# Matmul order and accumulation flags in the mLSTM and neighbourhood-attention scores, and merged GLA decay-factor subtractions

A Trainium2 kernel in Tile, reviewed for correctness before it was run.

## The reference

~~~python
import jax, jax.numpy as jnp
from jax import lax
import numpy as np
D_MODEL = 1024
BATCH = 1
SEQ = 256
DEPTH = 4
CTX_LEN = 256
GRID_W = 64
N_MIXERS = 3
EPS = 1e-6
A_HEADS = 8
A_DK = 64
A_DV = 128
A_QK = A_HEADS * A_DK
A_V = A_HEADS * A_DV
A_IN = 2 * A_QK + 2 * A_V + 4 * A_HEADS
A_CHUNK = 128
A_CONV = 3
A_FORGET_BIAS = 3.0
B_HEADS = 4
B_DK = D_MODEL // 2 // B_HEADS
B_DV = D_MODEL // B_HEADS
B_QK = B_HEADS * B_DK
B_V = B_HEADS * B_DV
B_RANK = 16
B_TAU = 16.0
B_IN = 2 * B_QK + 2 * B_V + 2 * B_RANK
B_CHUNK = 64
C_HEADS = 16
C_DH = D_MODEL // C_HEADS
C_WIN_ROWS = 8
C_WIN_COLS = 16
C_QBLOCK = 16
C_KSPAN = C_QBLOCK + C_WIN_COLS
FFN_DIM = 2816
FFN_CONV = 3
N_A = (DEPTH + 2) // 3
N_B = (DEPTH + 1) // 3
N_C = DEPTH // 3
kernel_name = "hybrid_mlstm_gla_natten_dit"
def rmsnorm(x, g):
    x32 = x.astype(jnp.float32)
    y = x32 * lax.rsqrt(jnp.mean(x32 * x32, axis=-1, keepdims=True) + EPS)
    return (y * g.astype(jnp.float32)).astype(x.dtype)
def dwconv3(x, w, b):
    xp = jnp.pad(x, ((0, 0), (1, 1), (0, 0)))
    return xp[:, :-2] * w[0] + xp[:, 1:-1] * w[1] + xp[:, 2:] * w[2] + b
def to_heads(x, h):
    b, t, _ = x.shape
    return x.reshape(b, t, h, -1).transpose(0, 2, 1, 3)
def from_heads(x):
    b, h, t, d = x.shape
    return x.transpose(0, 2, 1, 3).reshape(b, t, h * d)
def chunk_seq(x, L):
    b, h, t = x.shape[:3]
    x = x.reshape(b, h, t // L, L, *x.shape[3:])
    return jnp.moveaxis(x, 2, 0)
def unchunk(x):
    x = jnp.moveaxis(x, 0, 2)
    return x.reshape(x.shape[0], x.shape[1], -1, *x.shape[4:])
def mlstm_scan(q, k, v, ig, lf, state):
    L = A_CHUNK
    causal = jnp.tril(jnp.ones((L, L), bool))
    def step(carry, inp):
        C, n, m = carry
        qc, kc, vc, ic, fc = inp
        g = jnp.cumsum(fc, axis=-1)
        logD = jnp.where(causal, g[..., :, None] - g[..., None, :] + ic[..., None, :], -jnp.inf)
        m_inter = g + m[..., None]
        m_row = jnp.maximum(jnp.max(logD, axis=-1), m_inter)
        S = jnp.einsum('bhjd,bhsd->bhjs', qc, kc) * jnp.exp(logD - m_row[..., None])
        inter = jnp.exp(m_inter - m_row)
        num = jnp.einsum('bhjs,bhse->bhje', S, vc) + inter[..., None] * jnp.einsum('bhjd,bhde->bhje', qc, C)
        den = jnp.sum(S, axis=-1) + inter * jnp.einsum('bhjd,bhd->bhj', qc, n)
        h = num / jnp.maximum(jnp.abs(den), jnp.exp(-m_row))[..., None]
        gL = g[..., -1]
        logw = gL[..., None] - g + ic
        m_new = jnp.maximum(gL + m, jnp.max(logw, axis=-1))
        w = jnp.exp(logw - m_new[..., None])
        decay = jnp.exp(gL + m - m_new)
        C_new = decay[..., None, None] * C + jnp.einsum('bhs,bhsd,bhse->bhde', w, kc, vc)
        n_new = decay[..., None] * n + jnp.einsum('bhs,bhsd->bhd', w, kc)
        return (C_new, n_new, m_new), h
    xs = tuple(chunk_seq(t, L) for t in (q, k, v, ig, lf))
    state, h = lax.scan(step, state, xs)
    return unchunk(h), state
def gla_scan(q, k, v, g, S):
    L = B_CHUNK
    causal = jnp.tril(jnp.ones((L, L), bool))[..., None]
    def step(S, inp):
        qc, kc, vc, gc = inp
        G = jnp.cumsum(gc, axis=2)
        Dm = jnp.exp(jnp.where(causal, G[:, :, :, None, :] - G[:, :, None, :, :], -jnp.inf))
        A = jnp.einsum('bhjd,bhsd,bhjsd->bhjs', qc, kc, Dm)
        o = jnp.einsum('bhjs,bhse->bhje', A, vc) + jnp.einsum('bhjd,bhde->bhje', qc * jnp.exp(G), S)
        GL = G[:, :, -1]
        S_new = jnp.exp(GL)[..., None] * S + jnp.einsum('bhsd,bhse->bhde', kc * jnp.exp(GL[:, :, None] - G), vc)
        return S_new, o
    xs = tuple(chunk_seq(t, L) for t in (q, k, v, g))
    S, o = lax.scan(step, S, xs)
    return unchunk(o), S
def bidir_scan(scan_fn, ctx_f, lat_f, ctx_b, lat_b, state0):
    rev = lambda xs: tuple(jnp.flip(t, 2) for t in xs)
    hc_f, st = scan_fn(*ctx_f, state0)
    hl_f, _ = scan_fn(*lat_f, st)
    hc_b, st = scan_fn(*rev(ctx_b), state0)
    hl_b, _ = scan_fn(*rev(lat_b), st)
    return hc_f + jnp.flip(hc_b, 2), hl_f + jnp.flip(hl_b, 2)
def mixer_mlstm(h_ctx, h_lat, w_in, b_gate, conv_w, conv_b, w_out, ctx_out):
    def project(h):
        p = h @ w_in
        qk, v, o, gates = jnp.split(p, [2 * A_QK, 2 * A_QK + A_V, 2 * A_QK + 2 * A_V], axis=-1)
        qk = jax.nn.silu(dwconv3(qk, conv_w, conv_b))
        q, k = jnp.split(qk, 2, axis=-1)
        q = to_heads(q, A_HEADS).astype(jnp.float32) * (A_DK ** -0.5)
        k = to_heads(k, A_HEADS).astype(jnp.float32)
        v = to_heads(v, A_HEADS).astype(jnp.float32)
        b, t, _ = gates.shape
        g = (gates + b_gate).astype(jnp.float32).reshape(b, t, 4, A_HEADS).transpose(2, 0, 3, 1)
        fwd = (q, k, v, g[0], jax.nn.log_sigmoid(g[1]))
        bwd = (q, k, v, g[2], jax.nn.log_sigmoid(g[3]))
        return fwd, bwd, o
    cf, cb, o_c = project(h_ctx)
    lf, lb, o_l = project(h_lat)
    bn = h_lat.shape[0]
    state0 = (jnp.zeros((bn, A_HEADS, A_DK, A_DV), jnp.float32),
              jnp.zeros((bn, A_HEADS, A_DK), jnp.float32),
              jnp.zeros((bn, A_HEADS), jnp.float32))
    hc, hl = bidir_scan(mlstm_scan, cf, lf, cb, lb, state0)
    def out(hh, o):
        return (from_heads(hh).astype(o.dtype) * jax.nn.sigmoid(o)) @ w_out
    return (out(hc, o_c) if ctx_out else None), out(hl, o_l)
def mixer_gla(h_ctx, h_lat, w_in, w_a2, b_a, norm_g, w_out, ctx_out):
    def project(h):
        p = h @ w_in
        q, k, v, r, a = jnp.split(p, [B_QK, 2 * B_QK, 2 * B_QK + B_V, 2 * B_QK + 2 * B_V], axis=-1)
        q = to_heads(q, B_HEADS).astype(jnp.float32) * (B_DK ** -0.5)
        k = to_heads(k, B_HEADS).astype(jnp.float32)
        v = to_heads(v, B_HEADS).astype(jnp.float32)
        a = a.astype(jnp.float32)
        def decay(d):
            z = a[..., d * B_RANK:(d + 1) * B_RANK] @ w_a2[d].astype(jnp.float32) + b_a[d].astype(jnp.float32)
            return to_heads(jax.nn.log_sigmoid(z) / B_TAU, B_HEADS)
        return (q, k, v, decay(0)), (q, k, v, decay(1)), r
    cf, cb, r_c = project(h_ctx)
    lf, lb, r_l = project(h_lat)
    bn = h_lat.shape[0]
    state0 = jnp.zeros((bn, B_HEADS, B_DK, B_DV), jnp.float32)
    oc, ol = bidir_scan(gla_scan, cf, lf, cb, lb, state0)
    def out(oo, r):
        oo = oo * lax.rsqrt(jnp.mean(oo * oo, axis=-1, keepdims=True) + EPS) * norm_g.astype(jnp.float32)
        return (from_heads(oo).astype(r.dtype) * jax.nn.silu(r)) @ w_out
    return (out(oc, r_c) if ctx_out else None), out(ol, r_l)
def mixer_na(h_ctx, h_lat, w_in, rpb, w_out, ctx_out):
    bn, T, _ = h_lat.shape
    rows = T // GRID_W
    kr = min(C_WIN_ROWS, rows)
    scale = C_DH ** -0.5
    q_l, k_l, v_l = [t.reshape(bn, T, C_HEADS, C_DH) for t in jnp.split(h_lat @ w_in, 3, axis=-1)]
    q_c, k_c, v_c = [t.reshape(bn, -1, C_HEADS, C_DH) for t in jnp.split(h_ctx @ w_in, 3, axis=-1)]
    q_l = q_l * scale
    q_c = q_c * scale
    n_cb = GRID_W // C_QBLOCK
    col_q = np.arange(GRID_W).reshape(n_cb, C_QBLOCK)
    k_start = np.clip(np.arange(n_cb) * C_QBLOCK - C_WIN_COLS // 2, 0, GRID_W - C_KSPAN)
    col_k = k_start[:, None] + np.arange(C_KSPAN)
    c_start = np.clip(col_q - C_WIN_COLS // 2, 0, GRID_W - C_WIN_COLS)
    col_valid = (col_k[:, None, :] >= c_start[:, :, None]) & (col_k[:, None, :] < c_start[:, :, None] + C_WIN_COLS)
    dc = np.clip(col_k[:, None, :] - col_q[:, :, None] + C_WIN_COLS - 1, 0, 2 * C_WIN_COLS - 2)
    q_g = q_l.reshape(bn, rows, n_cb, C_QBLOCK, C_HEADS, C_DH)
    k_cols = k_l.reshape(bn, rows, GRID_W, C_HEADS, C_DH)[:, :, col_k]
    v_cols = v_l.reshape(bn, rows, GRID_W, C_HEADS, C_DH)[:, :, col_k]
    n_loc = kr * C_KSPAN
    def row_fn(r):
        rs = jnp.clip(r - kr // 2, 0, rows - kr)
        qr = lax.dynamic_index_in_dim(q_g, r, axis=1, keepdims=False)
        kw = lax.dynamic_slice_in_dim(k_cols, rs, kr, axis=1)
        vw = lax.dynamic_slice_in_dim(v_cols, rs, kr, axis=1)
        s_loc = jnp.einsum('bnqhd,brnkhd->bhnqrk', qr, kw).astype(jnp.float32)
        dr = rs + jnp.arange(kr) - r + (C_WIN_ROWS - 1)
        bias = rpb[:, dr[None, None, :, None], dc[:, :, None, :]].astype(jnp.float32)
        s_loc = jnp.where(col_valid[:, :, None, :], s_loc + bias, -jnp.inf)
        s_ctx = jnp.einsum('bnqhd,bjhd->bhnqj', qr, k_c).astype(jnp.float32)
        s = jnp.concatenate([s_loc.reshape(bn, C_HEADS, n_cb, C_QBLOCK, n_loc), s_ctx], axis=-1)
        p = jax.nn.softmax(s, axis=-1).astype(vw.dtype)
        p_loc = p[..., :n_loc].reshape(bn, C_HEADS, n_cb, C_QBLOCK, kr, C_KSPAN)
        o = (jnp.einsum('bhnqrk,brnkhd->bnqhd', p_loc, vw)
             + jnp.einsum('bhnqj,bjhd->bnqhd', p[..., n_loc:], v_c))
        return o.reshape(bn, GRID_W, C_HEADS, C_DH)
    o = lax.map(row_fn, jnp.arange(rows))
    y_lat = jnp.moveaxis(o, 0, 1).reshape(bn, T, D_MODEL) @ w_out
    y_ctx = None
    if ctx_out:
        s = jnp.einsum('bihd,bjhd->bhij', q_c, k_c).astype(jnp.float32)
        p = jax.nn.softmax(s, axis=-1).astype(v_c.dtype)
        y_ctx = jnp.einsum('bhij,bjhd->bihd', p, v_c).reshape(bn, -1, D_MODEL) @ w_out
    return y_ctx, y_lat
def conv_ffn(h, w_up, conv_w, conv_b, w_down):
    u = dwconv3(h @ w_up, conv_w, conv_b)
    a, g = jnp.split(u, 2, axis=-1)
    return (jax.nn.silu(g) * a) @ w_down
def setup_inputs(seed: int = 0) -> dict:
    key = jax.random.key(seed)
    ks = jax.random.split(key, 32)
    D = D_MODEL
    nrm = lambda k, shape, s: jax.random.normal(k, shape, jnp.float32) * s
    forget_off = jnp.tile(jnp.repeat(jnp.array([0.0, A_FORGET_BIAS], jnp.float32), A_HEADS), 2)
    return {
        "x": nrm(ks[0], (BATCH, SEQ, D), 1.0),
        "c": nrm(ks[1], (BATCH, D), 1.0),
        "ctx": nrm(ks[2], (BATCH, CTX_LEN, D), 1.0),
        "c_ctx": nrm(ks[3], (D,), 1.0),
        "w_ada": nrm(ks[4], (DEPTH, D, 6 * D), 0.5 * D ** -0.5),
        "b_ada": nrm(ks[5], (DEPTH, 6 * D), 0.02),
        "norm_mix": 1.0 + nrm(ks[6], (DEPTH, D), 0.02),
        "norm_ffn": 1.0 + nrm(ks[7], (DEPTH, D), 0.02),
        "w_up": nrm(ks[8], (DEPTH, D, 2 * FFN_DIM), D ** -0.5),
        "ffn_conv_w": nrm(ks[9], (DEPTH, FFN_CONV, 2 * FFN_DIM), FFN_CONV ** -0.5),
        "ffn_conv_b": nrm(ks[10], (DEPTH, 2 * FFN_DIM), 0.02),
        "w_down": nrm(ks[11], (DEPTH, FFN_DIM, D), FFN_DIM ** -0.5),
        "a_w_in": nrm(ks[12], (N_A, D, A_IN), D ** -0.5),
        "a_b_gate": nrm(ks[13], (N_A, 4 * A_HEADS), 0.1) + forget_off,
        "a_conv_w": nrm(ks[14], (N_A, A_CONV, 2 * A_QK), A_CONV ** -0.5),
        "a_conv_b": nrm(ks[15], (N_A, 2 * A_QK), 0.02),
        "a_w_out": nrm(ks[16], (N_A, A_V, D), A_V ** -0.5),
        "b_w_in": nrm(ks[17], (N_B, D, B_IN), D ** -0.5),
        "b_w_a2": nrm(ks[18], (N_B, 2, B_RANK, B_QK), B_RANK ** -0.5),
        "b_b_a": nrm(ks[19], (N_B, 2, B_QK), 0.1),
        "b_norm": 1.0 + nrm(ks[20], (N_B, B_DV), 0.02),
        "b_w_out": nrm(ks[21], (N_B, B_V, D), B_V ** -0.5),
        "c_w_in": nrm(ks[22], (N_C, D, 3 * D), D ** -0.5),
        "c_rpb": nrm(ks[23], (N_C, C_HEADS, 2 * C_WIN_ROWS - 1, 2 * C_WIN_COLS - 1), 0.1),
        "c_w_out": nrm(ks[24], (N_C, D, D), D ** -0.5),
        "norm_final": 1.0 + nrm(ks[25], (D,), 0.02),
    }
def reference(x, c, ctx, c_ctx, w_ada, b_ada, norm_mix, norm_ffn, w_up, ffn_conv_w, ffn_conv_b, w_down,
              a_w_in, a_b_gate, a_conv_w, a_conv_b, a_w_out,
              b_w_in, b_w_a2, b_b_a, b_norm, b_w_out,
              c_w_in, c_rpb, c_w_out, norm_final):
    x_lat, x_ctx = x, ctx
    s_lat = jax.nn.silu(c)
    s_ctx = jax.nn.silu(c_ctx)
    for i in range(DEPTH):
        last = i == DEPTH - 1
        m_lat = (s_lat @ w_ada[i] + b_ada[i])[:, None, :]
        m_ctx = s_ctx @ w_ada[i] + b_ada[i]
        sh1, sc1, g1, sh2, sc2, g2 = jnp.split(m_lat, 6, axis=-1)
        csh1, csc1, cg1, csh2, csc2, cg2 = jnp.split(m_ctx, 6, axis=-1)
        h_lat = rmsnorm(x_lat, norm_mix[i]) * (1.0 + sc1) + sh1
        h_ctx = rmsnorm(x_ctx, norm_mix[i]) * (1.0 + csc1) + csh1
        kind, j = i % N_MIXERS, i // N_MIXERS
        if kind == 0:
            y_ctx, y_lat = mixer_mlstm(h_ctx, h_lat, a_w_in[j], a_b_gate[j], a_conv_w[j], a_conv_b[j], a_w_out[j], not last)
        elif kind == 1:
            y_ctx, y_lat = mixer_gla(h_ctx, h_lat, b_w_in[j], b_w_a2[j], b_b_a[j], b_norm[j], b_w_out[j], not last)
        else:
            y_ctx, y_lat = mixer_na(h_ctx, h_lat, c_w_in[j], c_rpb[j], c_w_out[j], not last)
        x_lat = x_lat + g1 * y_lat
        h_lat = rmsnorm(x_lat, norm_ffn[i]) * (1.0 + sc2) + sh2
        x_lat = x_lat + g2 * conv_ffn(h_lat, w_up[i], ffn_conv_w[i], ffn_conv_b[i], w_down[i])
        if not last:
            x_ctx = x_ctx + cg1 * y_ctx
            h_ctx = rmsnorm(x_ctx, norm_ffn[i]) * (1.0 + csc2) + csh2
            x_ctx = x_ctx + cg2 * conv_ffn(h_ctx, w_up[i], ffn_conv_w[i], ffn_conv_b[i], w_down[i])
    return rmsnorm(x_lat, norm_final)
_drawn_inputs = setup_inputs
def setup_inputs(seed=0):
    import zlib
    import numpy as np
    out = dict(_drawn_inputs(seed))
    spreads = {}
    factors = {'norm_mix': 3.85,
     'norm_ffn': 4.448,
     'ffn_conv_b': 4.699,
     'a_conv_b': 10.843,
     'b_b_a': 5.017,
     'b_norm': 8.0,
     'c_rpb': 36.396,
     'norm_final': 8.069}
    for name, (base, spread) in spreads.items():
        noise = np.random.default_rng([zlib.crc32(name.encode()), seed]).standard_normal(out[name].shape)
        drawn = base * np.exp(spread * noise) if base else spread * noise
        out[name] = __import__('jax').numpy.asarray(drawn.astype(out[name].dtype))
    for name, factor in factors.items():
        out[name] = (out[name] * factor).astype(out[name].dtype)
    return out
~~~

## The kernel before

This version passed the check below.

Parts that the change does not touch are left out, as marked.

~~~python
import math
from contextlib import ExitStack
import concourse.bass as bass
import concourse.tile as tile
from concourse import mybir
from concourse.masks import make_identity
from concourse._compat import with_exitstack
F32 = mybir.dt.float32
F32R = mybir.dt.float32r
U8 = mybir.dt.uint8
AF = mybir.ActivationFunctionType
ALU = mybir.AluOpType
AX = mybir.AxisListType
PSUM = bass.MemoryType.PSUM
P = 128
D = 1024
KT = D // P
SEG = 256
T = 2 * SEG
DEPTH = 4
EPS = 1e-6
FF = 2816
FT = FF // P
GROUPS = [(0, 7), (7, 14), (14, 22)]
NEG = -1e30
LEVELS = [1, 2, 4, 8, 16, 32, 64]
Y_RING = 6
ADA_RING = 4
FFN_SLOTS = 4
FFN_RAWS = (2, 2, 2, 4)
MLSTM_V_RATE = (2 / 16, 5 / 16)
NA_V_RATE = 4 / 16
GLA_V_RATE = 0.4
GLA_RATE = 1.4
GLA_AHEAD = 3
GLA_REST = ((0,), (1,), (2,), (3,), (4,), (5,), (6,), (), (7,), ())
ADA_FROM, ADA_TO = 7, 3
ADA_MOST = 2
ADA_GAPS = (2, 1)
ADA_PAIR = 0.8
ADA0_ROOM = (0, 2, 1, 1, 1, 1, 1, 1, 1, 1, 2)
LAT_TAGS = ("s", "av", "av", "av")
V_TAGS = ("mm", "mm", "av", "av")
NORM_AT = 3
NORM_AT_LAT = 6
BEHIND = (4, 2)
ALL = slice(0, T)
SEGS = (slice(0, SEG), slice(SEG, T))
OFF_F = [{j: 128 * j for j in range(4)}, {j: 512 + 128 * (j - 1) for j in range(1, 4)},
         {2: 896, 3: 1024}, {3: 1152}]
OFF_B = [{0: 0, 2: 128, 3: 256}, {j: 384 + 128 * j for j in range(4)},
         {2: 896}, {2: 1024, 3: 1152}]
DW = 1280
# ... lines 54 to 180 left out
def backbone(ctx, tc, a, probe=None, depth=DEPTH):
    nc = tc.nc
    V, S, G, PE = nc.vector, nc.scalar, nc.gpsimd, nc.tensor
    cp = ctx.enter_context(tc.tile_pool(name="const", bufs=1))
    wraw = ctx.enter_context(tc.tile_pool(name="wraw", bufs=1))
    wsp = ctx.enter_context(tc.tile_pool(name="wsp", bufs=1))
    act = ctx.enter_context(tc.tile_pool(name="act", bufs=1))
    tmp = ctx.enter_context(tc.tile_pool(name="tmp", bufs=1))
    psp = ctx.enter_context(tc.tile_pool(name="psp", bufs=1, space=PSUM))
    def psum(tag, name):
        return psp.tile([P, 512], F32, tag=tag, name=name, bufs={"mm": 2, "s": 3, "av": 3}[tag])
    st = Stream(nc)
    def add_slots(pool, n, phase):
        for k in range(n):
            def make(k=k):
                return [pool.tile([P, 1024], F32R, tag=f"w{part}{k}", name="w" + part) for part in ("hi", "lo")]
            st.slots.append((make, phase))
    add_slots(wsp, 4, None)
    def add_raws(pool, n, phase):
        for k in range(n):
            st.raws.append((lambda k=k: pool.tile([P, 1024], F32, tag=f"raw{k}", name="raw"), phase))
# ... lines 202 to 206 left out
    st.rings["y"] = (Y_RING, lambda: act.tile([P, 1024], F32, tag="y", name="yraw", bufs=8))
    ident = cp.tile([P, P], F32, name="ident")
    make_identity(nc, ident)
    ones = cp.tile([P, P], F32, name="ones")
    V.memset(ones, 1.0)
    onesr = ones[:, 0:1].to_broadcast([P, SEG])
    epsc = cp.tile([P, 1], F32, name="epsc")
    V.memset(epsc, EPS)
    def load(name, shape, dt=F32):
        t = cp.tile([P] + list(shape), dt, name=name)
        return t
    x = act.tile([P, KT, T], F32, name="x")
# ... lines 219 to 232 left out
    msk = cp.tile([P, 7, P], U8, name="gmsk")
# ... lines 234 to 240 left out
    def ada_step(q, kt):
        def body(r0, r1):
# ... lines 243 to 249 left out
            if kt == KT - 1:
                sb = tmp.tile([P, 512], F32, tag="ua", name="adasb", bufs=2)
# ... lines 252 to 264 left out
    def new_mods(i):
        if mods[i] is None:
            mods[i] = cp.tile([P, 3, 2, 16], F32, tag="mod", name="mod", bufs=2)
            amul[i] = cp.tile([P, 2, 2, KT], F32, tag="amul", name="amul", bufs=2)
# ... lines 269 to 279 left out
    ada_cols = {}
    def ada_vectors(i, hf, first):
        if first:
            ada_cols[i] = st.cols()
# ... lines 284 to 338 left out
    def new_y(k):
        y[k] = act.tile([P, 2, T], F32R, tag="y", name="y", bufs=8)
# ... lines 341 to 343 left out
    def square(ot, seg, first, last, later=None):
        src = x[:, ot, SEGS[seg]]
        if first:
            sqacc[seg] = tmp.tile([P, SEG], F32, tag="sqacc", name="sqacc", bufs=2)
            S.activation(sqacc[seg], src, AF.Square)
            return
        t = tmp.tile([P, SEG], F32, tag="ns", name="sq", bufs=5)
# ... lines 351 to 377 left out
    def norm_rs(seg):
# ... lines 379 to 381 left out
        t = tmp.tile([P, SEG], F32, tag="ns", name="rln", bufs=5)
        b = tmp.tile([P, SEG], F32, tag="ns", name="rms", bufs=5)
        rstd[seg] = tmp.tile([P, SEG], F32, tag="rstd", name="rstd", bufs=2)
        rsqrt(rstd[seg], t, b, nps[seg][:, 0:SEG], 1.0 / D)
    def norm_ew(i, w, seg, fresh, mid=None):
# ... lines 387 to 389 left out
        for kt in range(KT + 1):
            if kt < KT:
                if fresh:
                    h[kt] = act.tile([P, 2, T], F32R, tag="h", name="h", bufs=KT)
                u = us[kt] = tmp.tile([P, SEG], F32, tag="ns", name="nu", bufs=5)
# ... lines 395 to 401 left out
            if mid and kt in mid:
                mid[kt]()
    def xupd(i, m, ot, seg, ps, first=False, last=False, sq=True, later=None):
        V.scalar_tensor_tensor(x[:, ot, SEGS[seg]], ps, mcol(i, m, seg, ot), x[:, ot, SEGS[seg]],
                               ALU.mult, ALU.add)
# ... lines 407 to 409 left out
    def scaled(kt):
        if not kt % 4:
            fin_out.append(act.tile([P, 4, SEG], F32, tag="h", name="fo", bufs=KT))
        S.activation(fin_out[kt // 4][:, kt % 4, :], x[:, kt, SEGS[1]], AF.Identity,
                     scale=small["gn"][:, 2 * DEPTH, kt:kt + 1])
    def out_units(i, m, src, tiles_of, sq, segs, boundary, more=None, rate=1):
        cols = ALL if len(segs) == 2 else SEGS[1]
        n = T if len(segs) == 2 else SEG
        def upd(ot, ps, c0):
            for sgi, sg in enumerate(segs):
                xupd(i, m, ot, sg, ps[:, c0 + sgi * SEG:c0 + sgi * SEG + SEG],
# ... lines 421 to 501 left out
    def first_tiles(i, w, tiles, segs):
# ... lines 503 to 549 left out
        st.add(body, *[("p" if t > 1 and len(segs) == 2 else "w", tiles[t][0]) for t in range(n)])
    def split_out(dst, src_f32, cols):
        S.activation(dst[:, 0, cols], src_f32, AF.Identity)
        V.tensor_tensor(dst[:, 1, cols], src_f32, dst[:, 0, cols].bitcast(F32), ALU.subtract)
    def conv3(dst, ps, cw, seg):
        S.activation(dst, ps, AF.Identity, bias=cw[:, 3:4], scale=cw[:, 1:2])
        V.scalar_tensor_tensor(dst[:, :, 1:SEG], ps[:, :, 0:SEG - 1], cw[:, 0:1], dst[:, :, 1:SEG],
                               ALU.mult, ALU.add)
        V.scalar_tensor_tensor(dst[:, :, 0:SEG - 1], ps[:, :, 1:SEG], cw[:, 2:3], dst[:, :, 0:SEG - 1],
                               ALU.mult, ALU.add)
    def seg3(ap):
        return ap.rearrange("p (s t) -> p s t", t=SEG)
    def spread(events, extra, room, most, gaps):
# ... lines 563 to 578 left out
    def ffn(i, segs, nxt):
# ... lines 580 to 585 left out
        def load_fc():
            fc["w"] = cp.tile([P, 2 * FT, 4], F32, tag="fcw", name="fcw", bufs=1)
# ... lines 588 to 597 left out
        def evac(k, which, ps, cs):
            w = ps.shape[1]
            if which == 0:
                ub["a"] = tmp.tile([P, T], F32, tag="ua", name="ua", bufs=2)[:, 0:w]
# ... lines 602 to 604 left out
            ua, ug = ub["a"], tmp.tile([P, T], F32, tag="ug", name="ug", bufs=2)[:, 0:w]
# ... lines 606 to 609 left out
            S.activation(ug, ug, AF.Silu)
            def product():
                V.tensor_tensor(ua, ua, ug, ALU.mult)
                S.activation(y[k][:, 0, cs], ua, AF.Identity)
# ... lines 614 to 622 left out
        def open_pool():
            pool = es.enter_context(tc.tile_pool(name=f"ff{i}", bufs=1))
            add_slots(pool, FFN_SLOTS, "ffn%d" % i)
            add_raws(pool, FFN_RAWS[i], "ffn%d" % i)
            if i + 1 < depth:
                st.acc = lambda: pool.tile([P, 512], F32, tag="ajunk", name="ajunk", bufs=1)
                st.cols = lambda: pool.tile([P, 2, 2, 48], F32, tag="acol", name="acol", bufs=1)
                st.rings["f%d" % (i + 1)] = (ADA_RING, lambda: pool.tile([P, 1024], F32, tag="ada", name="ada",
                                                                         bufs=ADA_RING))
            if i == 0:
                mf = act.tile([P, 2, T], F32, tag="y", name="gmf", bufs=8).rearrange("p a b -> p (a b)")[:, 0:7 * P]
# ... lines 634 to 680 left out
    def v_events(src, ngroups, put, more=None, per=0):
        for g in range(ngroups):
            stt = {}
            for kp in range(4):
# ... lines 685 to 701 left out
                st.add(body, ("w", src[g, kp]))
    def halves(u, evac, tag="mm", cols=ALL, n=T):
        s = {}
        def b0(w):
# ... lines 706 to 748 left out
    def mlstm(i, j, last):
        W = a["a_in"]
# ... lines 751 to 757 left out
        def start():
            mp["p"] = es.enter_context(tc.tile_pool(name=f"ml{i}", bufs=1))
            p = mp["p"]
            mp["v"] = p.tile([P, 4, 8, 130], F32, name="vtok")
            G.memset(mp["v"][:, :, :, 128:130], 2.0)
            fi = act.tile([P, 2, T], F32, tag="y", name="gFI", bufs=8)
# ... lines 764 to 767 left out
            mp["mf"] = p.tile([P, P], F32, name="mf")
            mp["mb"] = p.tile([P, P], F32, name="mb")
# ... lines 770 to 776 left out
        def qk_evac(which, pr):
            tix = pr + (4 if which == "k" else 0)
            def f(ps, cs):
                z = tmp.tile([P, T], F32, tag="ua", name="z", bufs=2)
                t = tmp.tile([P, T], F32, tag="ug", name="zt", bufs=2)
# ... lines 782 to 784 left out
                def silu():
                    V.scalar_tensor_tensor(z[:, 0:w], t[:, 0:w], 1.0, z[:, 0:w], ALU.add, ALU.mult)
                    for e in range(2):
                        S.activation(mp[which][pr][0][own[e], e, cs], z[own[e], 0:w], AF.Identity)
                    return low
                def low():
                    hl = mp[which][pr]
                    for e in range(2):
                        hi = hl[0][own[e], e, cs].bitcast(F32)
                        if which == "q":
                            V.tensor_tensor(hl[0][own[1 - e], e, cs], z[own[e], 0:w], hi, ALU.subtract)
                            continue
                        S.activation(hl[0][own[1 - e], e, cs], hi, AF.Identity)
                        for c0, c1, lo in hl[1]:
                            a0, a1 = max(c0, cs.start), min(c1, cs.stop)
                            if a0 < a1:
                                V.tensor_tensor(lo[own[e], a0 - c0:a1 - c0], z[own[e], a0 - cs.start:a1 - cs.start],
                                                hl[0][own[e], e, a0:a1].bitcast(F32), ALU.subtract)
                return silu
            return f
        own = [slice(0, 64), slice(64, 128)]
        def new_qk(which, pr):
            if pr % 2:
                t = act.tile([P, 2, T], F32R, tag="y", name=which, bufs=8)
            else:
                t = mp["p"].tile([P, 2, T], F32R, tag=which, name=which, bufs=1)
            lo = None
            if which == "k":
                if pr % 2:
                    lo = [(c, c + SEG, tmp.tile([P, SEG], F32R, tag="ns", name="kl", bufs=5)) for c in (0, SEG)]
                else:
                    lo = [(0, T, mp["p"].tile([P, T], F32R, tag="kl", name="kl", bufs=1))]
            mp[which][pr] = t, lo
        def gates():
            p = mp["p"]
            F, I = mp["F"], mp["I"]
            t0 = tmp.tile([P, T], F32, tag="ua", name="gt0", bufs=2)
            t1 = tmp.tile([P, T], F32, tag="ug", name="gt1", bufs=2)
# ... lines 823 to 825 left out
            S.activation(t0[0:64], t0[0:64], AF.Ln, bias=1.0)
            V.scalar_tensor_tensor(F, F, 0.0, t0[0:64], ALU.min, ALU.subtract)
            g = t1
            for sg in range(2):
                a0 = sg * SEG
                V.tensor_tensor_scan(g[0:32, a0:a0 + SEG], onesr[0:32], F[0:32, a0:a0 + SEG], 0.0,
                                     ALU.mult, ALU.add)
                rv = slice(a0 + SEG - 1, a0 - 1 if a0 else None, -1)
                V.tensor_tensor_scan(g[32:64, rv], onesr[32:64], F[32:64, rv], 0.0, ALU.mult, ALU.add)
            m = act.tile([P, 2, T], F32, tag="y", name="gm", bufs=8)[0:64, 0, :]
# ... lines 836 to 840 left out
            tot = p.tile([64, 1], F32, name="gtot")
            V.tensor_copy(tot[0:32], g[0:32, SEG - 1:SEG])
            V.tensor_copy(tot[32:64], g[32:64, 0:1])
            V.tensor_scalar(g[0:64, 0:SEG], g[0:64, 0:SEG], tot, None, ALU.subtract)
            nm = p.tile([P, T], F32R, name="gnm")
            V.tensor_tensor(I, I, g[0:64], ALU.subtract)
            V.tensor_tensor(g[0:64], g[0:64], m, ALU.subtract)
            V.tensor_copy(nm[0:64], g[0:64])
            V.tensor_tensor(nm[64:128], g[0:64], nm[0:64].bitcast(F32), ALU.subtract)
            mp["nm"] = nm
            mp["gate"] = (I, m)
            sel = p.tile([P, 64], F32R, name="sel")
            V.tensor_tensor(sel, ident[:, 0:64], ident[:, 64:128], ALU.add)
            mp["sel"] = sel
        def gates2():
# ... lines 856 to 861 left out
            aT = p.tile([P, 4, 2, 8], F32, name="aT")
            em = p.tile([P, 4, 2, 8], F32, name="em")
# ... lines 864 to 868 left out
        def ev_first(which, pr):
            def f(ps, seg):
                if seg == (segs[0] if which == "q" else 0):
                    new_qk(which, pr)
                return qk_evac(which, pr)(ps, SEGS[seg])
            return f
        def ev_o0(ps, seg):
            if seg == 0:
                mp["o"][0] = mp["p"].tile([P, T], F32, tag="osg", name="osg", bufs=3)
            S.activation(mp["o"][0][:, SEGS[seg]], ps, AF.Tanh, scale=0.5)
        both = [0, 1]
        if last:
            first_tiles(i, 0, [(W[j, 0], ev_gate, both), (W[j, 5], ev_first("k", 0), both),
                               (W[j, 6], ev_first("k", 1), both), (W[j, 1], ev_first("q", 0), [1])], both)
# ... lines 883 to 885 left out
        def put_v(g, c, ps):
            dst = mp["v"][:, c, 4 * g:4 * g + 4, 0:128]
            src = ps.rearrange("p (h d) -> p h d", d=128)
            (S.copy if c % 2 else V.tensor_copy)(dst, src)
        def qk_unit(which, pr):
            tix = pr + (4 if which == "k" else 0)
            def evac(ps):
                new_qk(which, pr)
                return qk_evac(which, pr)(ps, cols if which == "q" else ALL)
            if which == "q":
                return halves(W[j, 1 + tix], evac, cols=cols, n=n)
            return halves(W[j, 1 + tix], evac)
        def o_unit(hd):
            def evac(ps):
                t = mp["p"].tile([P, T], F32, tag="osg", name="osg", bufs=3)
# ... lines 901 to 906 left out
        def decay(hd, d):
# ... lines 908 to 910 left out
            ps = psum("av", "nmb")
            PE.matmul(ps, mp["sel"][:, c:c + 1].to_broadcast([P, P]), mp["nm"], start=True, stop=True)
            Dt = mp["p"].tile([P, DW], F32, tag="D", name="D" + nm, bufs=4)
            hs[hd]["D" + nm] = Dt
# ... lines 915 to 935 left out
        def apply(hd, d):
            nm, off, blocks = dirs[d]
            Dt = hs[hd]["D" + nm]
            for s in range(4):
                js = [jj for (s2, jj) in blocks if s2 == s]
                runs = []
                for jj in js:
                    if runs and runs[-1][-1] == jj - 1:
                        runs[-1].append(jj)
                    else:
                        runs.append([jj])
                bank, base = hs[hd]["S"][s]
                for r in runs:
                    o, w = off[s][r[0]], 128 * len(r)
                    c0 = base + 128 * r[0]
                    V.scalar_tensor_tensor(Dt[:, o:o + w], bank[:, c0:c0 + w], 0.125, Dt[:, o:o + w],
                                           ALU.mult, ALU.mult)
        def scores(hd):
            all_later()
            e = hd % 2
            q, (kh, kl) = mp["q"][hd // 2][0], mp["k"][hd // 2]
            if last:
                b0, b1 = psum("s", "sc"), psum("s", "sc")
                banks = [(b0, -256), (b0, 0), (b1, -256), (b1, 0)]
            else:
                b0, b1, b2 = psum("s", "sc"), psum("s", "sc"), psum("s", "sc")
                banks = [(b0, 0), (b1, 0), (b2, -256), (b2, 0)]
            hs[hd]["S"] = banks
            for s in range(4):
                bank, base = banks[s]
                j0 = 256 if (last or s >= 2) else 0
                c0, _, lo = next(z for z in kl if 128 * s < z[1])
                PE.matmul(bank[:, base + j0:base + 512], kh[:, e, 128 * s:128 * s + 128], q[:, e, j0:512],
                          start=True, stop=False)
                PE.matmul(bank[:, base + j0:base + 512], lo[own[e], 128 * s - c0:128 * s - c0 + 128],
                          q[own[e], e, j0:512], start=False, stop=True)
        def av(hd, d):
            nm, off, blocks = dirs[d]
            Dt = hs[hd]["D" + nm]
            c = 32 * d + hd
            for half in ([1] if last else [0, 1]):
                ps = psum("av", "avp")
                for jj in (2 * half, 2 * half + 1):
                    ss = [s for (s, j2) in blocks if j2 == jj]
                    dst = ps[:, 130 * (jj % 2):130 * (jj % 2) + 130]
                    for s in ss:
                        o = off[s][jj]
                        PE.matmul(dst, Dt[:, o:o + 128], mp["v"][:, s, hd, :], start=(s == ss[0]),
                                  stop=(s == ss[-1]))
                pv = ps[:, 0:260].rearrange("p (c e) -> p c e", e=130)
                den = pv[:, :, 128:129]
                em = mp["em"][:, 2 * half:2 * half + 2, d, hd:hd + 1]
                r = tmp.tile([P, 2, 1], F32, tag="rden", name="rden", bufs=4)
# ... lines 989 to 991 left out
                if d == 0:
                    t = mp["p"].tile([P, 2, 128], F32, tag="hh", name="hh", bufs=4)
                    V.tensor_tensor(t, pv[:, :, 0:128], r.to_broadcast([P, 2, 128]), ALU.mult)
                    hs[hd]["h", half] = t
                else:
# ... lines 997 to 1000 left out
        def gate(hd):
            ps = psum("av", "hT")
            for c in jl:
                c0 = 128 * c - (256 if last else 0)
                PE.transpose(ps[:, c0:c0 + 128], hs[hd]["h", c // 2][:, c % 2, :], ident)
            o = mp["o"].pop(hd)
            V.scalar_tensor_tensor(o[:, 0:n], o[:, 0:n], 1.0, ps[:, 0:n], ALU.add, ALU.mult)
# ... lines 1008 to 1010 left out
        for hd in range(10):
# ... lines 1012 to 1029 left out
            steps += [a1, a2, a4, a3] if hd < 8 else [a1, a2, a4] if hd == 8 else [a1]
        steps = ([gates] + [lambda: None] * last + [gates2]) + steps
        more = stepper(steps)
        v_events(a["a_v"][j], 2, put_v, more, MLSTM_V_RATE[last])
        units = []
        for pr in range(1, 4):
            units.append(qk_unit("q", pr))
            if pr > 1 or not last:
                units.append(qk_unit("k", pr))
            if pr > 1 or last:
                units.append(o_unit(2 * pr - 2))
            units.append(o_unit(2 * pr - 1))
# ... lines 1042 to 1049 left out
    def gla(i):
        W = a["b_in"]
        mp = {"qk": {}, "r": {}, "o": {}}
        es = ExitStack()
        TS = 1.0 / 16.0
        def start():
            p = mp["p"] = es.enter_context(tc.tile_pool(name=f"gl{i}", bufs=1))
            mp["v"] = p.tile([P, 4, D], F32, name="vtok")
            aw = act.tile([P, 2, T], F32, tag="y", name="arow", bufs=8)
# ... lines 1059 to 1061 left out
        def ev_a(ps, seg):
            S.activation(mp["a"][:, SEGS[seg]], ps[0:48], AF.Identity)
        def ev_q0(ps, seg):
            if seg == 0:
                mp["qk"][0] = mp["p"].tile([P, 2, T], F32, tag="qk", name="qk", bufs=2)
            S.activation(mp["qk"][0][:, 0, SEGS[seg]], ps, AF.Identity, scale=128.0 ** -0.5)
        def ev_k0(ps, seg):
            S.activation(mp["qk"][0][:, 1, SEGS[seg]], ps, AF.Identity)
        def ev_q1(ps, seg):
            if seg == 0:
                mp["qk"][1] = mp["p"].tile([P, 2, T], F32, tag="qk", name="qk", bufs=2)
            S.activation(mp["qk"][1][:, 0, SEGS[seg]], ps, AF.Identity, scale=128.0 ** -0.5)
        both = [0, 1]
        first_tiles(i, 0, [(W[0], ev_a, both), (W[1], ev_q0, both), (W[5], ev_k0, both), (W[2], ev_q1, both)], both)
# ... lines 1076 to 1079 left out
        def k_unit(hd):
            def evac(ps):
                if hd not in mp["qk"]:
                    mp["qk"][hd] = mp["p"].tile([P, 2, T], F32, tag="qk", name="qk", bufs=2)
                S.activation(mp["qk"][hd][:, 1, :], ps, AF.Identity)
            return halves(W[5 + hd], evac)
        def q_unit(hd):
            def evac(ps):
                if hd not in mp["qk"]:
                    mp["qk"][hd] = mp["p"].tile([P, 2, T], F32, tag="qk", name="qk", bufs=2)
                S.activation(mp["qk"][hd][:, 0, :], ps, AF.Identity, scale=128.0 ** -0.5)
            return halves(W[1 + hd], evac)
        def r_unit(t):
            def evac(ps):
                e = tmp.tile([P, T], F32, tag="ua", name="re", bufs=2)
# ... lines 1095 to 1097 left out
                g = mp["r"][t] = mp["p"].tile([P, T], F32, tag="rg", name="rg", bufs=4)
# ... lines 1099 to 1101 left out
        def decays1(hd):
            gs = act.tile([P, 2, T], F32, tag="y", name="G", bufs=8)
            e = act.tile([P, 2, T], F32, tag="y", name="ez", bufs=8)
            hs[hd] = {"G": gs, "ez": e}
            zs = []
            for d in range(2):
# ... lines 1108 to 1112 left out
            for d in range(2):
                b = small["bba"][:, 4 * d + hd:4 * d + hd + 1]
                S.activation(e[:, d, :], zs[d], AF.Abs, bias=b)
                V.tensor_scalar(gs[:, d, :], zs[d], b, 0.0, ALU.add, ALU.min)
            S.activation(e, e, AF.Exp, scale=-1.0)
            S.activation(e, e, AF.Ln, bias=1.0)
        def decays2(hd):
            gs, e = hs[hd]["G"], hs[hd].pop("ez")
            V.tensor_tensor(e, gs, e, ALU.subtract)
            for d in range(2):
                for sg in range(2):
                    a0 = sg * SEG
                    sl = slice(a0, a0 + SEG) if d == 0 else slice(a0 + SEG - 1, a0 - 1 if a0 else None, -1)
                    V.tensor_tensor_scan(gs[:, d, sl], onesr, e[:, d, sl], 0.0, ALU.mult, ALU.add)
        def fac_a(hd, li):
            gs = hs[hd]["G"]
            E = mp["p"].tile([P, 2, T], F32, tag="E", name="E", bufs=GLA_AHEAD + 1)
            hs[hd]["E", li] = E
            if li == 8:
                tb = tmp.tile([P, 2], F32, tag="gtot", name="gtot", bufs=2)
                V.tensor_scalar(tb[:, 0:1], gs[:, 0, SEG - 1:SEG], TS, None, ALU.mult)
                V.tensor_scalar(tb[:, 1:2], gs[:, 1, 0:1], TS, None, ALU.mult)
                for d in range(2):
                    S.activation(E[:, 1, SEGS[d]], gs[:, d, 0:SEG], AF.Exp, scale=-TS, bias=tb[:, d:d + 1])
                    S.activation(E[:, 0, SEGS[d]], gs[:, d, SEG:T], AF.Exp, scale=TS)
                return
            m = 1 << li
            nb = T // (2 * m)
            gf = gs[:, 0, :].rearrange("p (b s m) -> p b s m", s=2, m=m)
            gb = gs[:, 1, :].rearrange("p (b s m) -> p b s m", s=2, m=m)
            eq = E[:, 0, :].rearrange("p (b s m) -> p b s m", s=2, m=m)
            ek = E[:, 1, :].rearrange("p (b s m) -> p b s m", s=2, m=m)
            rf = gf[:, :, 0, m - 1:m].to_broadcast([P, nb, m])
            rb = gb[:, :, 1, 0:1].to_broadcast([P, nb, m])
            V.tensor_tensor(eq[:, :, 1, :], gf[:, :, 1, :], rf, ALU.subtract)
            V.tensor_tensor(ek[:, :, 0, :], rf, gf[:, :, 0, :], ALU.subtract)
            V.tensor_tensor(eq[:, :, 0, :], gb[:, :, 0, :], rb, ALU.subtract)
            V.tensor_tensor(ek[:, :, 1, :], rb, gb[:, :, 1, :], ALU.subtract)
            S.activation(E, E, AF.Exp, scale=TS)
        def fac_b(hd, li):
            E = hs[hd]["E", li]
            qk = mp["qk"][hd]
            if li == 8:
                e3 = lambda r: E[:, r, :].rearrange("p (d t) -> p d t", t=SEG)
                V.tensor_tensor(e3(0), e3(0), qk[:, 0:1, SEG:T].to_broadcast([P, 2, SEG]), ALU.mult)
                G.tensor_tensor(e3(1), e3(1), qk[:, 1:2, 0:SEG].to_broadcast([P, 2, SEG]), ALU.mult)
                return
            V.tensor_tensor(E[:, 0, :], E[:, 0, :], qk[:, 0, :], ALU.mult)
            G.tensor_tensor(E[:, 1, :], E[:, 1, :], qk[:, 1, :], ALU.mult)
        def diag(t, s2):
            v = t[:, 1024 * s2:1024 * s2 + 128]
            return bass.AP(v.tensor, v.offset, [list(v.ap[0]), [384 if s2 else 640, 2], [1, 128]])
        def at_cols(at, s, j0, n):
            o = 512 * s + j0 if s < 2 else 1024 + 256 * (s - 2) + j0 - 256
            return at[:, o:o + n]
        def level_mm(hd, li):
            E = mp["qk"][hd] if li < 0 else hs[hd].pop(("E", li))
# ... lines 1170 to 1174 left out
        def level_put(hd, li, pv):
            if li < 0:
                at = mp["p"].tile([P, 1536], F32, tag="AT", name="AT", bufs=2)
# ... lines 1178 to 1180 left out
            else:
                for s2 in range(2):
                    V.copy_predicated(diag(hs[hd]["AT"], s2), msk[:, li:li + 1, :].to_broadcast([P, 2, P]),
                                      pv[:, 2 * s2:2 * s2 + 2])
        def prepare(hd, n):
# ... lines 1186 to 1194 left out
        def offdiag(hd):
            E = hs[hd].pop(("E", 7))
# ... lines 1197 to 1203 left out
        def cross(hd):
            E = hs[hd].pop(("E", 8))
            ps = psum("s", "cx")
            for s in range(2):
                for d in range(2):
                    c0 = SEG * d + 128 * s
                    PE.matmul(ps[:, SEG * s:SEG * s + SEG], E[:, 1, c0:c0 + 128], E[:, 0, SEGS[d]],
                              start=(d == 0), stop=(d == 1))
            at = hs[hd]["AT"]
            S.copy(at[:, 0:1024].rearrange("p (s j) -> p s j", j=T)[:, :, SEG:T],
                   ps.rearrange("p (s j) -> p s j", j=SEG))
        def av(hd, part):
            at = hs[hd]["AT"]
            e = part // 2
            c0 = hd * 256 + 128 * e
            if part % 2 == 0:
                hs[hd]["o", e] = psum("av", "go")
            ps = hs[hd]["o", e]
            for s in (0, 2) if part % 2 == 0 else (1, 3):
                if s < 2:
                    PE.matmul(ps, mp["v"][:, s, c0:c0 + 128], at_cols(at, s, 0, T), start=(s == 0), stop=False,
                              skip_group_check=True)
                else:
                    PE.matmul(ps[:, SEG:T], mp["v"][:, s, c0:c0 + 128], at_cols(at, s, SEG, SEG), start=False,
                              stop=(s == 3), skip_group_check=True)
            if part % 2:
                hs[hd]["sq", e] = tmp.tile([P, T], F32, tag=("ua", "ug")[e], name="osq", bufs=2)
# ... lines 1231 to 1236 left out
        def fin(hd, part):
            if part == 0:
                t = hs[hd]["rs"] = tmp.tile([P, T], F32, tag="ug", name="ors", bufs=2)
                ln_tables()
                rsqrt(t, tmp.tile([P, T], F32, tag="ua", name="rt", bufs=2),
                      tmp.tile([P, T], F32, tag="ug", name="rb", bufs=2), hs[hd]["n"], 1.0 / 256)
# ... lines 1243 to 1245 left out
            o = tmp.tile([P, T], F32, tag="ua", name="on", bufs=2)
# ... lines 1247 to 1249 left out
            V.tensor_tensor(g, g, o, ALU.mult)
            split_out(new_y(2 * hd + e), g, ALL)
            if e == 1:
                del hs[hd]
# ... lines 1254 to 1298 left out
    def na(i):
        W = a["c_in"]
        mp = {"q": {}, "k": {}, "B": {}}
        es = ExitStack()
        def start():
            p = mp["p"] = es.enter_context(tc.tile_pool(name=f"na{i}", bufs=1))
            mp["v"] = p.tile([P, 4, D], F32, name="vtok")
            mp["cm"] = p.tile([P, 64], F32, name="ncm")
            nc.sync.dma_start(mp["cm"], a["ncmask"])
            mp["ai"] = p.tile([P, P], F32, name="nai")
            nc.sync.dma_start(mp["ai"], a["antid"])
        def bias_load(hd):
            b = mp["p"].tile([P, 6, 64], F32, tag="B", name="B", bufs=3)
            r = a["rpb"]
            for bb in range(2):
                o = r.offset + (hd * 7 + bb) * 128
                nc.sync.dma_start(b[64 * bb:64 * bb + 64], bass.AP(r.tensor, o, [[1, 64], [128, 6], [1, 64]]))
            G.tensor_tensor(b, b, mp["cm"][:, None, :].to_broadcast([P, 6, 64]), ALU.add)
            mp["B"][hd] = b
        st.add(start)
        st.add(lambda: (bias_load(0), bias_load(1)))
        own = [slice(0, 64), slice(64, 128)]
        def ev_q(pr, ps, c0, n):
            blocks = lambda t: t.rearrange("p (t n) -> p t n", n=128)
            for e in range(2):
                src = blocks(ps[own[e]])
                hi, lo = [blocks(mp["q"][pr][own[z], e, c0:c0 + n])[:, :, ::-1] for z in (e, 1 - e)]
                S.activation(hi, src, AF.Identity, scale=0.125)
                V.scalar_tensor_tensor(lo, src, 0.125, hi.bitcast(F32), ALU.mult, ALU.subtract)
        def ev_k(pr, ps, c0, n):
            kh, kl = mp["k"][pr]
            cs = slice(c0, c0 + n)
            for e in range(2):
                S.activation(kh[own[e], e, cs], ps[own[e]], AF.Identity)
                V.tensor_tensor(kl[own[e], cs], ps[own[e]], kh[own[e], e, cs].bitcast(F32), ALU.subtract)
                S.activation(kh[own[1 - e], e, cs], ps[own[e]], AF.Identity)
        def new(which, pr):
            if which == "q":
                mp["q"][pr] = act.tile([P, 2, T], F32R, tag="y", name="q", bufs=8)
            else:
                mp["k"][pr] = (mp["p"].tile([P, 2, T], F32R, tag="kh", name="kh", bufs=2),
                               mp["p"].tile([P, T], F32R, tag="kl", name="kl", bufs=2))
# ... lines 1341 to 1348 left out
                new(which, pr)
                (ev_q if which == "q" else ev_k)(pr, ps, 0, T)
            return halves(W[pr + (8 if which == "k" else 0)], evac)
        both = [0, 1]
        first_tiles(i, 0, [(W[0], ev_first("q", 0), both), (W[8], ev_first("k", 0), both),
                           (W[1], ev_first("q", 1), both), (W[9], ev_first("k", 1), both)], both)
        def put_v(g, c, ps):
            (S.copy if c % 2 else V.tensor_copy)(mp["v"][:, c, 512 * g:512 * g + 512], ps)
        hs = {}
        def scores(hd):
            e = hd % 2
            q, (kh, kl) = mp["q"][hd // 2], mp["k"][hd // 2]
            def product(ps, qs, ks):
                PE.matmul(ps, q[:, e, qs], kh[:, e, ks], start=True, stop=False)
                PE.matmul(ps, q[own[e], e, qs], kl[own[e], ks], start=False, stop=True)
            B = mp["B"].pop(hd)
            hs[hd] = {}
            pc = psum("s", "sx")
            for t in range(2):
                product(pc[:, SEG * t:SEG * t + SEG], slice(128 * t, 128 * t + 128), SEGS[0])
            p = mp["p"]
            sums = tmp.tile([P, 4], F32, tag="nsum", name="nsum", bufs=2)
            mx = tmp.tile([P, 4], F32, tag="nmx", name="nmx", bufs=2)
            ec = p.tile([P, 2, SEG], F32, tag="ec", name="ec", bufs=2)
            pcv = pc.rearrange("p (t k) -> p t k", k=SEG)
            V.tensor_reduce(mx[:, 2:4], pcv, AX.X, ALU.max, negate=True)
            for t in range(2):
                S.activation(ec[:, t, :], pcv[:, t, :], AF.Exp, bias=mx[:, 2 + t:3 + t],
                             accum_out=sums[:, 2 + t:3 + t])
            el = []
            for t in range(2):
                ps = psum("s", "sl")
                product(ps, slice(SEG + 128 * t, SEG + 128 * t + 128), ALL)
                m0 = 2 - 2 * t
                V.tensor_tensor(ps[:, SEG:T], ps[:, SEG:T], B[:, m0:m0 + 4, :].rearrange("p m k -> p (m k)"),
                                ALU.add)
                V.tensor_reduce(mx[:, t:t + 1], ps, AX.X, ALU.max, negate=True)
                el.append(p.tile([P, T], F32, tag="el", name="el", bufs=4))
                S.activation(el[t], ps, AF.Exp, bias=mx[:, t:t + 1], accum_out=sums[:, t:t + 1])
            hs[hd].update(ec=ec, el=el, sums=sums)
        def norm(hd):
            z = hs[hd]
            V.reciprocal(z["sums"], z["sums"])
            for t in range(2):
                V.tensor_scalar(z["ec"][:, t, :], z["ec"][:, t, :], z["sums"][:, 2 + t:3 + t], None, ALU.mult)
                V.tensor_scalar(z["el"][t], z["el"][t], z["sums"][:, t:t + 1], None, ALU.mult)
        def trans(hd):
            z = hs[hd]
            pt = mp["p"].tile([P, 6, SEG], F32, tag="PT", name="PT", bufs=2)
# ... lines 1398 to 1412 left out
        def av(pr):
            ps = psum("av", "no")
            for c in range(6):
                for e in range(2):
                    hd = 2 * pr + e
                    lat = c >= 2
                    ch = c - 2 if lat else c
                    cs = SEGS[1] if lat else SEGS[0]
                    PE.matmul(ps[64 * e:64 * e + 64, cs], mp["v"][:, ch, 64 * hd:64 * hd + 64], hs[hd][:, c, :],
                              start=(c in (0, 2)), stop=(c in (1, 5)), skip_group_check=True)
            del hs[2 * pr], hs[2 * pr + 1], mp["q"][pr], mp["k"][pr]
            split_out(new_y(pr), ps, ALL)
        steps = []
        for pr in range(9):
# ... lines 1427 to 1458 left out
    with tc.manual_schedule():
# ... lines 1460 to 1481 left out
        for i in range(depth):
            last = i == DEPTH - 1
            segs = [1] if last else [0, 1]
            e0 = len(st.events)
            if i % 3 == 0:
                mlstm(i, i // 3, last)
            elif i % 3 == 1:
                gla(i)
            else:
                na(i)
            if i == 0:
# ... lines 1493 to 1496 left out
                for n_, e in enumerate(ev):
                    st.events.append(e)
                    for _ in range(ADA0_ROOM[min(n_, len(ADA0_ROOM) - 1)]):
                        if rest:
                            st.add(*rest.pop())
                assert not rest
            if probe:
                st.add(lambda i=i: nc.sync.dma_start(probe["m%d" % i], x))
# ... lines 1505 to 1525 left out
def layout(**inp):
# ... lines 1527 to 1556 left out
    for j in range(2):
# ... lines 1558 to 1560 left out
        bp = np.zeros((P,), w.dtype)
        for r0, c0 in ((0, 8), (32, 24), (64, 0), (96, 16)):
            gp[:, r0:r0 + 8] = gt[:, c0:c0 + 8]
            bp[r0:r0 + 8] = f["a_b_gate"][j][c0:c0 + 8]
# ... lines 1565 to 1616 left out
def kernel(**inputs):
# ... lines 1618 to 1622 left out
    for name, v in layout(**inputs).items():
        arrays[f"in_{name}_dram"] = v
        args[name] = nc.dram_tensor(f"in_{name}_dram", v.shape, mybir.dt.from_np(v.dtype),
                                    kind="ExternalInput").ap()
    args["out"] = nc.dram_tensor("out_0_dram", (P, KT, SEG), F32, kind="ExternalOutput").ap()
# ... lines 1628 to 1633 left out
~~~

## The change

In both `scores` functions the full-height high-part matmuls are issued together, followed by the 64-row low-part corrections, so the tensor engine changes operand height once per head instead of once per product. Products that share a PSUM bank raise `start` only on the first matmul into that bank. In the GLA `fac_a`, four vector subtractions per level become two. Hand-built access patterns walk the forward and backward halves of the cumulative decay in one instruction.

~~~diff
--- before.py
+++ after.py
@@ -960,16 +960,20 @@
             else:
                 b0, b1, b2 = psum("s", "sc"), psum("s", "sc"), psum("s", "sc")
                 banks = [(b0, 0), (b1, 0), (b2, -256), (b2, 0)]
             hs[hd]["S"] = banks
-            for s in range(4):
-                bank, base = banks[s]
-                j0 = 256 if (last or s >= 2) else 0
-                c0, _, lo = next(z for z in kl if 128 * s < z[1])
-                PE.matmul(bank[:, base + j0:base + 512], kh[:, e, 128 * s:128 * s + 128], q[:, e, j0:512],
-                          start=True, stop=False)
-                PE.matmul(bank[:, base + j0:base + 512], lo[own[e], 128 * s - c0:128 * s - c0 + 128],
-                          q[own[e], e, j0:512], start=False, stop=True)
+            for rows in (P, 64):
+                for s in range(4):
+                    bank, base = banks[s]
+                    j0 = 256 if (last or s >= 2) else 0
+                    dst = bank[:, base + j0:base + 512]
+                    if rows == P:
+                        PE.matmul(dst, kh[:, e, 128 * s:128 * s + 128], q[:, e, j0:512],
+                                  start=(s == 0 or banks[s - 1][0] is not bank), stop=False, skip_group_check=True)
+                    else:
+                        c0, _, lo = next(z for z in kl if 128 * s < z[1])
+                        PE.matmul(dst, lo[own[e], 128 * s - c0:128 * s - c0 + 128], q[own[e], e, j0:512],
+                                  start=False, stop=True, skip_group_check=True)
         def av(hd, d):
             nm, off, blocks = dirs[d]
             Dt = hs[hd]["D" + nm]
             c = 32 * d + hd
@@ -1137,18 +1141,14 @@
                     S.activation(E[:, 0, SEGS[d]], gs[:, d, SEG:T], AF.Exp, scale=TS)
                 return
             m = 1 << li
             nb = T // (2 * m)
-            gf = gs[:, 0, :].rearrange("p (b s m) -> p b s m", s=2, m=m)
-            gb = gs[:, 1, :].rearrange("p (b s m) -> p b s m", s=2, m=m)
-            eq = E[:, 0, :].rearrange("p (b s m) -> p b s m", s=2, m=m)
-            ek = E[:, 1, :].rearrange("p (b s m) -> p b s m", s=2, m=m)
-            rf = gf[:, :, 0, m - 1:m].to_broadcast([P, nb, m])
-            rb = gb[:, :, 1, 0:1].to_broadcast([P, nb, m])
-            V.tensor_tensor(eq[:, :, 1, :], gf[:, :, 1, :], rf, ALU.subtract)
-            V.tensor_tensor(ek[:, :, 0, :], rf, gf[:, :, 0, :], ALU.subtract)
-            V.tensor_tensor(eq[:, :, 0, :], gb[:, :, 0, :], rb, ALU.subtract)
-            V.tensor_tensor(ek[:, :, 1, :], rb, gb[:, :, 1, :], ALU.subtract)
+            g = gs.rearrange("p d t -> p (d t)")
+            def view(first, between, inner):
+                return bass.AP(g.tensor, g.offset + first, [list(g.ap[0]), [2 * m, nb], [between, 2], [inner, m]])
+            eq, ek = [E[:, r, :].rearrange("p (b s m) -> p b s m", s=2, m=m) for r in range(2)]
+            V.tensor_tensor(eq, view(T, m - T, 1), view(T + m, -T - 1, 0), ALU.subtract)
+            V.tensor_tensor(ek, view(m - 1, T + 1, 0), view(0, T + m, 1), ALU.subtract)
             S.activation(E, E, AF.Exp, scale=TS)
         def fac_b(hd, li):
             E = hs[hd]["E", li]
             qk = mp["qk"][hd]
@@ -1357,16 +1357,19 @@
         hs = {}
         def scores(hd):
             e = hd % 2
             q, (kh, kl) = mp["q"][hd // 2], mp["k"][hd // 2]
-            def product(ps, qs, ks):
-                PE.matmul(ps, q[:, e, qs], kh[:, e, ks], start=True, stop=False)
-                PE.matmul(ps, q[own[e], e, qs], kl[own[e], ks], start=False, stop=True)
+            pc = psum("s", "sx")
+            pl = [psum("s", "sl") for t in range(2)]
+            products = [(pc[:, SEG * t:SEG * t + SEG], slice(128 * t, 128 * t + 128), SEGS[0], t == 0)
+                        for t in range(2)]
+            products += [(pl[t], slice(SEG + 128 * t, SEG + 128 * t + 128), ALL, True) for t in range(2)]
+            for ps, qs, ks, first in products:
+                PE.matmul(ps, q[:, e, qs], kh[:, e, ks], start=first, stop=False, skip_group_check=True)
+            for ps, qs, ks, _ in products:
+                PE.matmul(ps, q[own[e], e, qs], kl[own[e], ks], start=False, stop=True, skip_group_check=True)
             B = mp["B"].pop(hd)
             hs[hd] = {}
-            pc = psum("s", "sx")
-            for t in range(2):
-                product(pc[:, SEG * t:SEG * t + SEG], slice(128 * t, 128 * t + 128), SEGS[0])
             p = mp["p"]
             sums = tmp.tile([P, 4], F32, tag="nsum", name="nsum", bufs=2)
             mx = tmp.tile([P, 4], F32, tag="nmx", name="nmx", bufs=2)
             ec = p.tile([P, 2, SEG], F32, tag="ec", name="ec", bufs=2)
@@ -1376,10 +1379,9 @@
                 S.activation(ec[:, t, :], pcv[:, t, :], AF.Exp, bias=mx[:, 2 + t:3 + t],
                              accum_out=sums[:, 2 + t:3 + t])
             el = []
             for t in range(2):
-                ps = psum("s", "sl")
-                product(ps, slice(SEG + 128 * t, SEG + 128 * t + 128), ALL)
+                ps = pl[t]
                 m0 = 2 - 2 * t
                 V.tensor_tensor(ps[:, SEG:T], ps[:, SEG:T], B[:, m0:m0 + 4, :].rearrange("p m k -> p (m k)"),
                                 ALU.add)
                 V.tensor_reduce(mx[:, t:t + 1], ps, AX.X, ALU.max, negate=True)
~~~

## The check

The check is the build for the chip, then a run in the instruction-level simulator with its race detector on. The run must end, and the outputs must be finite and agree with the reference within bounds. The ways it can end:

A. it passes
B. a data race: two accesses to the same memory (SBUF, PSUM or DRAM) that nothing orders, a PSUM bank conflict among them
C. a semaphore race: a wait that different increments can meet, or an increment or clear that is not ordered with a wait and can change what the wait sees
D. deadlock or hang: instructions wait on each other for ever, whether the build finds the cycle, the simulator stops, or the run times out
E. NaN or inf turns up in an output or on the way
F. wrong values: finite, but they differ from the reference by more than the check allows
G. a read of memory that was never written or still holds another tile's data, or an access out of bounds
H. the build refuses the kernel: no space, an operand or instruction that the hardware rules do not allow, or a check of the builder such as low-precision accumulation
I. the chip stops the program with an error

## The review, before the run

**PSUM accumulation flags (highest risk).** Two groups are now open in one bank at the same time.
- mLSTM, not last: the banks are b0, b1, b2, b2. s=2 writes `b2[:, 0:256]` and s=3 writes `b2[:, 256:512]`. `start=(s == 0 or banks[s - 1][0] is not bank)` gives True, True, True, False.
- mLSTM, last: the banks are b0, b0, b1, b1, and the flags are True, False, True, False.
- The Trainium skill's PSUM page says a starting matmul clears the written-bits of the whole 2 KiB bank over the quadrants it writes. A later non-starting matmul then overwrites where the bit is clear.
- Every output here has M=128, so all four quadrants are cleared. The second group's high part therefore overwrites, and both low parts accumulate.
- No second `start` reaches a bank with an open group. Had s=3 kept `start=True`, s=2's low part would have replaced its high part.
- NA `pc`: the flags are `t == 0`, so True then False, on columns 0:256 and 256:512. `pl[0]` and `pl[1]` are whole banks with `start=True`.
- Each destination still receives its high part and then its low part, so the sums do not change. `skip_group_check=True` covers the interleaved groups.

**PSUM slots.** Tag "s" has 3 buffers.
- mLSTM already kept b0, b1 and b2 live until `apply`, and they are first written in the same order.
- NA now needs `pc`, `pl[0]` and `pl[1]` live together, where the old code could recycle `pc` for the second `sl`. That takes exactly 3 of 3.
- The readers of the previous head's three tiles (`tensor_reduce`, the Exp activations) precede the next `scores` in program order, so the slots come free.
- A deadlock would need another "s" tile held open across a step. Some visible NA users are on "mm" (`halves`, `V_TAGS`) and "av" (`av`, `V_TAGS`); `LAT_TAGS` also names "s".
- `trans` and the non-last path of `out_units` are not shown. This is the remaining doubt about slots.

**Engine order.** V and S read each bank after its last low matmul, through tracked tile dependencies. `pc`, `pl[0]` and `pl[1]` are separate banks, so V's in-place add on `ps[:, SEG:T]` does not meet PE in the same bank. Within one call `e` is fixed, so all low matmuls use the same row half.

**GLA views.** T=512, and the flattened `gs` row has 1024 elements. For block b and inner index i:
- `view(T, m - T, 1)`: s=0 gives T+2mb+i (backward, first half). s=1 gives m+2mb+i (forward, second half). Both match the old first operands.
- `view(T + m, -T - 1, 0)`: s=0 gives T+m+2mb, the old `rb`. s=1 gives m-1+2mb, the old `rf`.
- `view(m - 1, T + 1, 0)`: gives `rf`, then `rb`.
- `view(0, T + m, 1)`: gives forward first half, then backward second half.
- The signs are kept: `eq` is value minus reference and `ek` is reference minus value.
- Bounds: the largest index is T+m+(T-2m)+(m-1) = 1023. The smallest is 0, and the views with a negative step never go below m-1. Nothing leaves the row.
- At m=1, nb is 256 and the last count is 1. At li=7, m=128 and nb=2. Both are fine.

**Operand legality.** Each operand has three free dimensions. The Trainium skill's page on DVE scalar operands and state describes a tensor-tensor layout of three 3-D patterns, and partitions are separate from those. Negative steps already occur in the reversed scans, zero inner steps in the old broadcasts, and hand-built SBUF patterns in `diag`. Shapes agree at [P, nb, 2, m]. Steps of at most 640 in magnitude fit 16 bits.

**Initialised data.** `decays2` scans all four segment and direction parts of `gs` before `fac_a` reads them. Both halves of `E` are fully written before the Exp.

**Low-part slices.** `c0, _, lo = next(z for z in kl if 128 * s < z[1])` is unchanged, and the `lo` slices stay inside their 256- or 512-column tiles.

**Least trusted place:** the non-starting first matmul into the second half of a bank (`pc`, b2). It works only because the clear is bank-wide.

Chances: A 0.87, B 0.01, C 0.005, D 0.035, E 0.01, F 0.03, G 0.015, H 0.02, I 0.005.

Forecast: A.

## The result

The version passed the check. It also gave the right result on a Trainium2 chip.

## Which parts matter

Each of these was run through the same check:

- the change without its part at lines 964 to 971 (from `for s in range(4):`) of the kernel before: passed the check

## Why

**Shared banks in the mLSTM scores.** When the layer is not the last, `banks = [(b0, 0), (b1, 0), (b2, -256), (b2, 0)]`. The expression `start=(s == 0 or banks[s - 1][0] is not bank)` then gives True, True, True, False. In the last layer the banks are b0, b0, b1, b1 and the flags are True, False, True, False.

So each bank gets exactly one starting matmul, and it is the first matmul issued there. Every output covers 128 partitions, so that start clears the written-bits in all four quadrants of the bank. The second product's high part finds its columns clear and overwrites. Both low parts, issued with `start=False`, find the bits set and add.

The slip that would break this is keeping `start=True` on all four high matmuls, as in the old code. There it was harmless, because each product finished its low part before the next product started. In the new order, the start for s=3 would clear the bits of s=2's open group. The low part of s=2 would then replace its high part, giving finite wrong scores (not run). Dropping `start` everywhere would add onto what an earlier tile left in the bank wherever the written-bits are still set (not run).

**Shared bank in the neighbourhood-attention scores.** `pc` holds two products, with the flag `t == 0`. The banks `pl[0]` and `pl[1]` hold one product each, with the flag True. The same reasoning applies.

**Order on the banks.** The matmuls that write the scores run on one engine and complete in program order. The other accesses shown (`apply` in mLSTM; the reductions, the bias add, which also writes `ps` in place, and the Exp activations in neighbourhood attention) come later in the code and depend on the same tiles.

**Slots.** `pc` and both `pl` tiles are now written before any of them is read, so three "s" slots must be free at once. The tag has exactly three. The readers of the previous head's tiles stand earlier in the code, so they are the holders and the new matmuls are the waiters. Nothing printed makes a holder wait on a later matmul. An extra "s" tile held until after the call would leave one slot too few (not run). Some users of the tag lie in lines left out above, so for those only the passing build and run close the question.

**Merged subtractions in `fac_a`.** The flattened row has 1024 elements, with the forward half at 0 and the backward half at 512.
- `view(T, m - T, 1)` starts in the backward half and reaches m + 2mb + i in the forward half for s=1. These are the old first operands of `eq`.
- `view(T + m, -T - 1, 0)` gives T + m + 2mb and then m - 1 + 2mb, which are the old `rb` and `rf`.
- `ek` takes its references from `view(m - 1, T + 1, 0)` and its values from `view(0, T + m, 1)`.

The sign stays value minus reference for `eq` and reference minus value for `ek`. The smallest index is 0 and the largest is 1023, so nothing leaves the row. A step of `-T` in place of `-T - 1` would read the forward reference one element late. That stays in bounds and gives wrong values (not run).

**What the runs settle.** The whole change passed. It also passed with the old mLSTM loop in place, so the GLA and neighbourhood-attention parts hold together without the mLSTM part, and the mLSTM part holds when added. The GLA and neighbourhood-attention parts were never separated, no run had a wrong flag, and no timing is shown.

## On a chip

A simulator pass leaves open whether the silicon clears and sets the written-bits as modelled, and a mistake there would be silent: the Trainium skill's PSUM page says that a group whose bits are cleared by another group's start gives wrong numbers and no error. Here a Trainium2 run also gave the right result, which covers the flag order in this kernel but none of the wrong variants.

## The review in hindsight

The forecast of a pass was right. The deciding step was writing out the flags per bank, "gives True, True, True, False" and "True, False, True, False", and then following the bits: "The second group's high part therefore overwrites, and both low parts accumulate." That, with the same step for `pc`, settles the shared banks, where the reorder changes what `start` means. The second step was expanding the four `view` calls into the old operands and bounding them at 1023.

The slot argument was left partly open, with `trans` and part of `out_units` named as the remaining doubt. The visible code supports the count of three tiles in three slots, and the passing run closed the rest. No real flaw stands out.

## What to carry to other kernels

When matmuls that share a PSUM bank are reordered so that several accumulation groups are open together, list the start flag of every matmul per bank. Check that, while those groups are open, no matmul but the first one issued in that bank and quadrant starts, that the start covers every quadrant the later groups write without a start of their own, and that groups sharing a quadrant use disjoint columns. When all tiles of a tag are now written before the first is read, count them, with any other tile of the tag still held, against the slots. When several operands are folded into one hand-built access pattern, expand the first and last index of each dimension against the old slices.
